# A change to a kernel

A Trainium2 kernel in Tile for eight cores. Each change is traced through the code before it is run; then its result is given, and at the end why.

## The inputs

From the reference program:

~~~python
D_MODEL = 2048
BATCH = 1
SEQ = 512
DEPTH = 1
EXPAND = 2
D_MIX = EXPAND * D_MODEL
W_CONV = D_MIX // 2
W_ATTN = D_MIX - W_CONV
HEAD_DIM = 128
N_HEADS = W_ATTN // HEAD_DIM
CONV_WIDTH = 31
Q_BLOCK = 128
LN_EPS = 1e-5
DN_ALPHA = (2.0 * DEPTH) ** 0.25
DN_BETA = (8.0 * DEPTH) ** -0.25
SPLIT_SIZES = (
    W_CONV,
    W_CONV,
    W_CONV,
    W_ATTN,
    W_ATTN,
    W_ATTN,
    N_HEADS,
    W_ATTN,
)
D_IN = sum(SPLIT_SIZES)
kernel_name = "hybrid_conformer_conv_fox_attn_deepnorm"
_drawn_inputs = setup_float32
def setup_float32(seed: int = 0) -> dict:
    key = jax.random.key(0)
    ks = jax.random.split(key, 12)
    x = jax.random.normal(ks[0], (BATCH, SEQ, D_MODEL), jnp.float32)
    w_in = jax.random.normal(ks[1], (D_MODEL, D_IN), jnp.float32) * D_MODEL ** -0.5
    b_small = 0.02 * jax.random.normal(ks[2], (D_IN,), jnp.float32)
    b_forget = 2.0 + 2.0 * jax.random.uniform(ks[3], (N_HEADS,), jnp.float32)
    f_off = sum(SPLIT_SIZES[:6])
    b_in = b_small.at[f_off:f_off + N_HEADS].set(b_forget)
    w_dw = jax.random.normal(ks[4], (CONV_WIDTH, W_CONV), jnp.float32) * CONV_WIDTH ** -0.5
    b_dw = 0.02 * jax.random.normal(ks[5], (W_CONV,), jnp.float32)
    g_conv_norm = 1.0 + 0.05 * jax.random.normal(ks[6], (W_CONV,), jnp.float32)
    b_conv_norm = 0.02 * jax.random.normal(ks[7], (W_CONV,), jnp.float32)
    w_out = jax.random.normal(ks[8], (D_MIX, D_MODEL), jnp.float32) * (D_MIX ** -0.5) * DN_BETA
    b_out = 0.02 * jax.random.normal(ks[9], (D_MODEL,), jnp.float32)
    g_post = 1.0 + 0.05 * jax.random.normal(ks[10], (D_MODEL,), jnp.float32)
    b_post = 0.02 * jax.random.normal(ks[11], (D_MODEL,), jnp.float32)
    return {"x": x, "w_in": w_in, "b_in": b_in, "w_dw": w_dw, "b_dw": b_dw,
            "g_conv_norm": g_conv_norm, "b_conv_norm": b_conv_norm,
            "w_out": w_out, "b_out": b_out, "g_post": g_post, "b_post": b_post}
def setup_float32(seed=0):
    import zlib
    import numpy as np
    out = dict(_drawn_inputs(seed))
    spreads = {}
    factors = {'b_dw': 8.0, 'g_conv_norm': 7.41, 'b_conv_norm': 28.145, 'b_out': 3.336, 'b_post': 2.912}
    for name, (base, spread) in spreads.items():
        noise = np.random.default_rng([zlib.crc32(name.encode()), seed]).standard_normal(out[name].shape)
        drawn = base * np.exp(spread * noise) if base else spread * noise
        out[name] = __import__('jax').numpy.asarray(drawn.astype(out[name].dtype))
    for name, factor in factors.items():
        out[name] = (out[name] * factor).astype(out[name].dtype)
    return out
def setup_inputs():
    return {k: jnp.asarray(v).astype(jnp.bfloat16) for k, v in setup_float32(0).items()}
~~~

## The kernel

This version passes the check below. Lines that stand in the diff are not repeated here, as marked.

~~~python
import math
import concourse.bass as bass
from concourse.libnrt import PhysicalAddress, get_dma_mask_from_physical, logical_to_physical_core_id
from concourse import mybir
F32 = mybir.dt.float32
BF16 = mybir.dt.bfloat16
ALU = mybir.AluOpType
ACTF = mybir.ActivationFunctionType
AX = mybir.AxisListType
ENG = mybir.EngineType
GROUPS = [list(range(8))]
ALL = ("core_a", "core_b", "hbm")
D = 2048
S = 512
EPS = 1e-5
ALPHA = 2.0 ** 0.25
SCALE = 1.0 / math.sqrt(128.0)
def input_shard_spec():
    return {
        "w_dw": (None, ALL),
        "b_dw": (ALL,),
        "g_conv_norm": (ALL,),
# ... lines 23 to 30 stand in the diff
    x, w_in, b_in = ins["x"], ins["w_in"], ins["b_in"]
    w_dw, w_out = ins["w_dw"], ins["w_out"]
    out = outs[0]
    x2 = x[0]
    with (
        tc.sbuf_pool(name="big", bufs=1) as big,
        tc.sbuf_pool(name="work", bufs=2) as work,
        tc.tile_pool(name="dram", bufs=1, space=bass.MemoryType.DRAM) as dpool,
        tc.psum_pool(name="ps", bufs=1) as ps,
    ):
        ident = big.tile([128, 128], BF16, name="ident")
# ... lines 42 to 49 stand in the diff
                                pattern=[[-1, 128]], channel_multiplier=1)
        tri = big.tile([128, 128], F32, name="tri")
        nc.gpsimd.memset(tri[:], 1.0)
        nc.gpsimd.affine_select(out=tri[:], in_=tri[:], compare_op=ALU.is_ge, fill=0.0, base=0,
# ... lines 54 to 61 stand in the diff
        nc.gpsimd.memset(inv8[:], 1.0 / D)
        sel_conv = big.tile([31, 4, 8], BF16, name="sel_conv")
# ... lines 64 to 78 stand in the diff
        pidp = nc.gpsimd.partition_id()
        xnt = big.tile([128, 4, D], BF16, name="xnt", tag="A")
# ... lines 81 to 95 stand in the diff
                nc.sync.dma_start(out=t[:, :, 256:258], in_=w3[:, :, bass.ds(pid * 2 + 12288, 2)])
        rows = big.tile([16, 256], BF16, name="rows")
        wd_sb = big.tile([31, 256], BF16, name="wd_sb")
        bvf = big.tile([128, 258], BF16, name="bvf")
        bsec = b_in[0:12288].rearrange("(s c) -> s c", c=2048)
        nc.gpsimd.dma_start(out=rows[0:6, :], in_=bsec[:, bass.ds(pidp * 256, 256)])
        nc.gpsimd.dma_start(out=rows[6:7, :], in_=b_in[bass.ds(pidp * 256 + 12304, 256)].unsqueeze(0))
# ... lines 103 to 112 stand in the diff
        nc.sync.dma_start(out=bvf[:, 0:256], in_=b_in[bass.ds(pid * 256 + 10240, 256)].partition_broadcast(128))
        nc.sync.dma_start(out=bvf[:, 256:258], in_=b_in[bass.ds(pid * 2 + 12288, 2)].partition_broadcast(128))
        load_w("q")
        load_w("k")
        load_w("ga")
        load_w("gc")
        wo = big.tile([128, 32, 256], BF16, name="wo")
# ... lines 120 to 128 stand in the diff
        sched.__enter__()
# ... lines 130 to 137 stand in the diff
                    kk = kg * 8 + j
                    nc.tensor.transpose(pt[:, j, :], xn[st][:, kk * 128:(kk + 1) * 128], ident[:])
# ... lines 140 to 168 stand in the diff
                if kk == 0:
                    box.append(mm_tile())
                p = box[0]
                nc.tensor.matmul(p[:], lhsT=W[name][:, kk, ct * 128:(ct + 1) * 128], rhs=xT[:, kk, :],
                                 start=kk == 0, stop=kk == 15)
                if kk == 15:
                    done(p)
            return [lambda kk=kk: step(kk) for kk in range(16)]
        def run(steps):
            for f in steps:
                f()
# ... lines 180 to 191 stand in the diff
                nc.scalar.activation(vb[:], pv[:], ACTF.Identity, bias=colv[:, ct, 0:1], scale=1.0)
# ... lines 193 to 200 stand in the diff
        vS = big.tile([128, 4, 256], BF16, name="vS")
        fl = big.tile([128, 2, 4], F32, name="fl")
        for st in range(4):
            p = mm_tile()
            for kk in range(16):
                nc.tensor.matmul(p[:, 0:258], lhsT=xT[:, kk, st * 128:(st + 1) * 128], rhs=W["v"][:, kk, :],
                                 start=kk == 0, stop=kk == 15)
            nc.vector.tensor_tensor(vS[:, st, :], p[:, 0:256], bvf[:, 0:256], ALU.add)
            nc.vector.tensor_tensor(fl[:, :, st], p[:, 256:258], bvf[:, 256:258], ALU.add)
        fa = big.tile([128, 8], F32, name="fa")
        fl2 = fl[:].rearrange("p h t -> p (h t)")
        nc.vector.scalar_tensor_tensor(fa[:], fl2, -1.0, fl2, ALU.mult, ALU.max)
        nc.scalar.activation(fa[:], fa[:], ACTF.Exp, scale=-1.0)
        nc.scalar.activation(fa[:], fa[:], ACTF.Ln, bias=1.0)
        lf = big.tile([128, 2, 4], F32, name="lf")
        nc.vector.scalar_tensor_tensor(lf[:].rearrange("p h t -> p (h t)"), fl2, 0.0, fa[:], ALU.min, ALU.subtract)
        lpre = big.tile([128, 2, 4], F32, name="lpre")
        nc.vector.memset(lpre[:], 0.0)
        for t in range(1, 4):
            nc.vector.tensor_tensor(lpre[:, :, t], lpre[:, :, t - 1], lf[:, :, t - 1], ALU.add)
        qT = big.tile([128, 2, S], BF16, name="qT")
        kT = big.tile([128, 2, S], BF16, name="kT")
        def q_done(h):
            return lambda p: nc.vector.tensor_scalar(qT[:, h, :], p[:], colv[:, h, 3:4], SCALE, ALU.add, ALU.mult)
        def k_done(h):
            return lambda p: nc.scalar.activation(kT[:, h, :], p[:], ACTF.Identity, bias=colv[:, h, 4:5], scale=1.0)
        run(proj_steps("q", 0, q_done(0)))
        pcum = ps.tile([8, 128], F32, name="pcum", tag="sm", bufs=1)
        nc.tensor.matmul(pcum[:], lhsT=lf[:].rearrange("p h t -> p (h t)"), rhs=tri[:], start=True, stop=False)
# ... lines 230 to 247 stand in the diff
        for ct in range(2):
            p = mm_tile()
            for b in range(8):
                for g4 in range(4):
                    g = ct * 4 + g4
                    nc.tensor.matmul(p[32 * g4:32 * g4 + 32, :], lhsT=wst[:, g * 8 + b, :],
                                     rhs=u4[:, g, 28 - 4 * b:28 - 4 * b + S], start=b == 0, stop=b == 7,
                                     tile_position=(0, 32 * g4))
# ... lines 256 to 261 stand in the diff
                t = work.tile([128, S], F32, name="tg")
                nc.scalar.activation(t[:], p[:], ACTF.Tanh, bias=hcol[:, ct, bi:bi + 1], scale=0.5)
                zb = work.tile([128, S], F32, name="vb")
                nc.scalar.activation(zb[:], p[:], ACTF.Identity, bias=colv[:, ct, bi:bi + 1], scale=1.0)
                g = big.tile([128, S], F32, name=f"g_{name}{ct}")
                nc.vector.scalar_tensor_tensor(g[:], t[:], 1.0, zb[:], ALU.add, ALU.mult)
                G[name, ct] = g
                if (name, ct) in after:
                    after[name, ct]()
            return f
        after = {}
        srow = big.tile([1, 2, 2, S], BF16, name="srow")
        srecv = big.tile([8, 2, 2, S], BF16, name="srecv")
        y = {}
        yg = {}
        yga = big.tile([128, 2, 8, S], BF16, name="yga", tag="A")
        ygc = big.tile([128, 2, 8, S], BF16, name="ygc")
        for i, nm in enumerate(("a0", "a1", "c0", "c1")):
            y[nm] = big.tile([128, S], BF16, name="y_" + nm)
            yg[nm] = (yga, ygc)[i // 2][:, i % 2]
        cctx = tc.collective(replica_groups=GROUPS, shared_outs=[srecv[:], yga[:], ygc[:]], sems=5, stream="y")
        cc = cctx.__enter__()
        def send_y(nm):
            sem = cc.sems[1 + list(yg).index(nm)]
# ... lines 286 to 293 stand in the diff
        def fl_(n):
            for _ in range(n):
                if fill:
                    fill.pop(0)()
        def conv_stats(i):
            src = (cb, cq)[i]
            p = ps.tile([128, S], F32, name="pS", tag="S", bufs=2)
            for ct in range(2):
                nc.tensor.matmul(p[0:1, :], lhsT=onesb[:], rhs=src[:, ct, :], start=ct == 0, stop=ct == 1)
# ... lines 303 to 320 stand in the diff
            nc.scalar.activation(var[:], var[:], ACTF.Exp, scale=-0.5)
            for ct in range(2):
# ... lines 323 to 335 stand in the diff
        st_ = {}
        def att_s(h, qb):
            nk = (qb + 1) * 128
            p = ps.tile([128, S], F32, name="pS", tag="S", bufs=2)
# ... lines 340 to 346 stand in the diff
            rs = work.tile([128, 1], F32, name="rs", bufs=3)
            nc.scalar.activation(pe[:, 0:nk], lg[:, 0:nk], ACTF.Exp, bias=mx[:], scale=1.0, accum_out=rs[:])
            nc.vector.tensor_scalar(rs[:], rs[:], 2.0, None, ALU.mult)
            nc.vector.reciprocal(rs[:], rs[:])
            nc.vector.tensor_scalar(pe[:, 0:nk], pe[:, 0:nk], rs[:], None, ALU.mult)
            st_[h, qb] = pe
        def att_pt(h, qb):
            pe = st_[h, qb]
            pt = ps.tile([128, 8, 128], BF16, name="pt", tag="tr", bufs=2)
            for kb in range(qb + 1):
                nc.tensor.transpose(pt[:, kb, :], pe[:, kb * 128:(kb + 1) * 128], ident[:])
            pts = work.tile([128, 4, 128], BF16, name="pts")
            nc.scalar.copy(pts[:, 0:qb + 1, :], pt[:, 0:qb + 1, :])
            st_[h, qb] = pts
        po = {}
        def att_pv(h, qb):
            nk = (qb + 1) * 128
            if qb == 0:
                po[h] = mm_tile()
            pts = st_[h, qb]
            for kb in range(qb + 1):
                nc.tensor.matmul(po[h][:, qb * 128:nk], lhsT=vS[:, kb, h * 128:(h + 1) * 128], rhs=pts[:, kb, :],
                                 start=kb == 0, stop=kb == qb)
# ... lines 370 to 383 stand in the diff
        att_s(0, 1)
        fl_(4)
        for i in range(2, 10):
            if i < 8:
                att_s(*SEQ[i])
            fl_(3)
            att_pt(*SEQ[i - 2])
# ... lines 391 to 402 stand in the diff
        cctx.__exit__(None, None, None)
        dummy = work.tile([1, 1], F32, name="dummy")
        nc.scalar.activation(dummy[:], y["c1"][0:1, 0:1], ACTF.Square)
# ... lines 406 to 412 stand in the diff
            if first:
                op[st] = mm_tile()
# ... lines 415 to 459 stand in the diff
                pa = PhysicalAddress.from_phys(phys0)
                if rank == 0:
                    total = 0
# ... lines 463 to 475 stand in the diff
                out_part(st, nm, first=i == 0)
# ... lines 477 to 503 stand in the diff
~~~

## The check

Each version is built for the chip and then run in the instruction-level simulator with its race detector on. The run must end, and the outputs must be finite and agree with the reference within bounds. A version can fail by a data race, a semaphore race, a deadlock, NaN or inf, wrong values, a read of memory that it has not written, or a refusal by the build. The simulator fills memory that was never written with NaN and refuses most reads of bytes that still belong to an earlier tile. Tile gives a tile its slot at its first write; tiles of one tag take their slots in the order in which the code first writes them, while other ready work may be reordered; a deadlock over slots is found when the kernel is built. The race detector takes semaphore waits and drains, with what follows from them, as order. Queue order serves between TensorE's matmuls and transposes, except in the row-tile case below; on another engine it does not order a compute instruction's write after an earlier compute instruction's read, whatever the distance. It also counts as data races, when nothing orders them, two engines on one PSUM bank and 32-partition quadrant, reads included; two matmuls from different row tiles of one tiling mode into one bank and quadrant; and two Pool instructions in which different Q7 cores both read or both write the same 16 partitions, the cores being counted from each operand's start partition. A wait on an engine's compute instruction covers its earlier compute instructions. Most reads of SBUF or PSUM bytes last written under another tensor's name are refused, padding included.

## Change 1, to the kernel above

~~~diff
--- before.py
+++ after.py
@@ -23,8 +23,6 @@
         "b_conv_norm": (ALL,),
         "w_out": (None, ALL),
         "b_out": (ALL,),
-        "g_post": (ALL,),
-        "b_post": (ALL,),
     }
 def kernel(tc, ins, outs):
     nc = tc.nc
@@ -42,8 +40,6 @@
         nc.gpsimd.memset(ident[:], 0.0)
         nc.gpsimd.affine_select(out=ident[:], in_=ident[:], compare_op=ALU.not_equal, fill=1.0, base=0,
                                 pattern=[[-1, 128]], channel_multiplier=1)
-        ident32 = big.tile([128, 128], F32, name="ident32")
-        nc.gpsimd.tensor_copy(ident32[:], ident[:])
         negmask = big.tile([128, 128], BF16, name="negmask")
         nc.gpsimd.memset(negmask[:], 0.0)
         nc.gpsimd.affine_select(out=negmask[:], in_=negmask[:], compare_op=ALU.is_ge, fill=-1e30, base=0,
@@ -54,8 +50,6 @@
                                 pattern=[[1, 128]], channel_multiplier=-1)
         ones32 = big.tile([128, 128], F32, name="ones32")
         nc.gpsimd.memset(ones32[:], 1.0)
-        neg1 = big.tile([8, 128], F32, name="neg1")
-        nc.gpsimd.memset(neg1[:], -1.0)
         onesb = big.tile([128, 1], BF16, name="onesb")
         nc.gpsimd.memset(onesb[:], 1.0)
         inv8 = big.tile([8, 128], BF16, name="inv8")
@@ -64,15 +58,6 @@
         nc.gpsimd.memset(sel_conv[:], 0.0)
         nc.gpsimd.affine_select(out=sel_conv[:], in_=sel_conv[:], compare_op=ALU.not_equal, fill=1.0, base=-30,
                                 pattern=[[1, 4], [4, 8]], channel_multiplier=1)
-        bdm = big.tile([8, 2, 4], F32, name="bdm")
-        nc.gpsimd.memset(bdm[:], 0.0)
-        nc.gpsimd.affine_select(out=bdm[:], in_=bdm[:], compare_op=ALU.not_equal, fill=1.0, base=0,
-                                pattern=[[-4, 2], [-1, 4]], channel_multiplier=1)
-        sel16 = big.tile([16, 2], F32, name="sel16")
-        nc.gpsimd.memset(sel16[:], 0.0)
-        for r in range(8):
-            nc.gpsimd.affine_select(out=sel16[:], in_=sel16[:], compare_op=ALU.not_equal, fill=1.0 / D, base=-2 * r,
-                                    pattern=[[-1, 2]], channel_multiplier=1)
         epsb = big.tile([128, 1], F32, name="epsb")
         nc.gpsimd.memset(epsb[:], EPS)
         pid = nc.sync.partition_id()
@@ -81,15 +66,18 @@
         xn = [xnt[:, i, :] for i in range(4)]
         def load_x(i):
             nc.sync.dma_start(out=xn[i], in_=x2[i * 128:(i + 1) * 128, :])
+        wu = big.tile([128, S], BF16, name="wu")
+        nc.vector.memset(wu[:], 0.0)
         OFF = dict(gv=0, gg=2048, gc=4096, q=6144, k=8192, v=10240, ga=12304)
         w3 = w_in[:, :].rearrange("(k p) c -> p k c", p=128)
         W = {}
-        def load_w(name, parts=2):
+        def load_w(name, parts=2, which=None):
             wd = 258 if name == "v" else 256
-            t = big.tile([128, 16, wd], BF16, name="w_" + name, tag="w", bufs=4)
-            W[name] = t
+            if name not in W:
+                W[name] = big.tile([128, 16, wd], BF16, name="w_" + name, tag="w", bufs=4)
+            t = W[name]
             n = 16 // parts
-            for j in range(parts):
+            for j in which or range(parts):
                 nc.sync.dma_start(out=t[:, j * n:(j + 1) * n, 0:256],
                                   in_=w3[:, j * n:(j + 1) * n, bass.ds(pid * 256 + OFF[name], 256)])
             if name == "v":
@@ -103,10 +91,12 @@
         for i, nm in enumerate(("b_dw", "g_conv_norm", "b_conv_norm")):
             nc.gpsimd.dma_start(out=rows[7 + i:8 + i, :], in_=ins[nm][:].unsqueeze(0))
         nc.gpsimd.dma_start(out=wd_sb[:], in_=w_dw[:, :])
-        load_x(0)
-        load_w("gg")
+        for hf in range(2):
+            nc.sync.dma_start(out=xn[0][:, hf * 1024:(hf + 1) * 1024], in_=x2[0:128, hf * 1024:(hf + 1) * 1024])
         load_x(1)
+        load_w("gg", 4, (0, 1))
         load_x(2)
+        load_w("gg", 4, (2, 3))
         load_x(3)
         load_w("gv")
         load_w("v")
@@ -120,9 +110,8 @@
         wo3 = w_out[:, :].rearrange("(k p) c -> p k c", p=128)
         for j in (2, 3, 0, 1):
             nc.sync.dma_start(out=wo[:, j * 8:(j + 1) * 8, :], in_=wo3[:, j * 8:(j + 1) * 8, :])
-        pvec = big.tile([128, 3, 256], BF16, name="pvec")
-        for i, nm in enumerate(("b_out", "g_post", "b_post")):
-            nc.sync.dma_start(out=pvec[:, i, :], in_=ins[nm][:].partition_broadcast(128))
+        pvec = big.tile([128, 256], BF16, name="pvec")
+        nc.sync.dma_start(out=pvec[:], in_=ins["b_out"][:].partition_broadcast(128))
         xr = big.tile([128, 4, 256], BF16, name="xr")
         nc.sync.dma_start(out=xr[:], in_=x2[:, bass.ds(pid * 256, 256)].rearrange("(t p) c -> p t c", p=128))
         sched = tc.manual_schedule(engines={ENG.PE})
@@ -130,8 +119,13 @@
         xT = big.tile([128, 16, S], BF16, name="xT", tag="B")
         def mm_tile():
             return ps.tile([128, S], F32, name="mm", tag="mm", bufs=3)
-        pgg = [mm_tile() for _ in range(2)]
-        for st in range(4):
+        def s_tile():
+            return ps.tile([128, S], F32, name="pS", tag="S", bufs=2)
+        warm = s_tile()
+        for _ in range(6):
+            nc.tensor.matmul(warm[:], lhsT=wu[:, 0:128], rhs=wu[:], start=True, stop=True)
+        pgg = [[mm_tile(), s_tile()] for _ in range(2)]
+        def x_tr(st):
             for kg in range(2):
                 pt = ps.tile([128, 8, 128], BF16, name="pt", tag="tr", bufs=2)
                 for j in range(8):
@@ -140,29 +134,41 @@
                 dst = xT[:, kg * 8:(kg + 1) * 8, st * 128:(st + 1) * 128]
                 nc.vector.tensor_copy(dst[:, 0:4, :], pt[:, 0:4, :])
                 nc.scalar.copy(dst[:, 4:8, :], pt[:, 4:8, :])
-            for ct in range(2):
-                for kk in range(16):
-                    nc.tensor.matmul(pgg[ct][:, st * 128:(st + 1) * 128], lhsT=W["gg"][:, kk, ct * 128:(ct + 1) * 128],
-                                     rhs=xT[:, kk, st * 128:(st + 1) * 128], start=kk == 0, stop=kk == 15)
+        def gg_mm(s0, s1, k0, k1):
+            for kk in range(k0, k1):
+                for ct in range(2):
+                    nc.tensor.matmul(pgg[ct][s0 // 256][:, s0 % 256:s0 % 256 + s1 - s0], lhsT=W["gg"][:, kk, ct * 128:(ct + 1) * 128],
+                                     rhs=xT[:, kk, s0:s1], start=kk == 0, stop=kk == 15)
+        x_tr(0)
+        x_tr(1)
+        gg_mm(0, 256, 0, 8)
+        x_tr(2)
+        gg_mm(256, 384, 0, 8)
+        gg_mm(0, 256, 8, 16)
+        gg_mm(256, 384, 8, 16)
+        x_tr(3)
+        gg_mm(384, 512, 0, 16)
         colv = big.tile([128, 2, 10], F32, name="colv")
         hcol = big.tile([128, 2, 10], F32, name="hcol")
-        for ct in range(2):
-            pc = ps.tile([128, 10], BF16, name="pc", tag="sm", bufs=1)
-            nc.tensor.transpose(pc[:], rows[0:10, ct * 128:(ct + 1) * 128], ident[0:10, 0:10])
-            nc.vector.tensor_copy(colv[:, ct, :], pc[:])
-        nc.vector.tensor_scalar(hcol[:], colv[:], 0.5, None, ALU.mult)
-        w4p = ps.tile([128, 8, 8], F32, name="w4p", tag="sm", bufs=1)
-        for j in range(4):
-            for g in range(8):
-                nc.tensor.matmul(w4p[32 * j:32 * j + 32, g, :], lhsT=wd_sb[:, 32 * g:32 * g + 32],
-                                 rhs=sel_conv[:, j, :], start=True, stop=True, tile_position=(0, 32 * j))
+        def col_vectors():
+            pc = ps.tile([128, 2, 10], BF16, name="pc", tag="sm", bufs=1)
+            for ct in range(2):
+                nc.tensor.transpose(pc[:, ct, :], rows[0:10, ct * 128:(ct + 1) * 128], ident[0:10, 0:10])
+            nc.vector.tensor_copy(colv[:], pc[:])
+            nc.vector.tensor_scalar(hcol[:], colv[:], 0.5, None, ALU.mult)
         w4 = big.tile([128, 64], F32, name="w4")
-        nc.vector.tensor_scalar(w4[:], w4p[:].rearrange("p a b -> p (a b)"), 0.5, None, ALU.mult)
         mask32 = big.tile([128, 32], F32, name="mask32")
-        nc.vector.tensor_reduce(mask32[:], ident[:].rearrange("p (j c) -> p c j", j=4), AX.X, ALU.add)
         wst = big.tile([128, 64, 32], BF16, name="wst")
-        nc.vector.tensor_tensor(wst[:], w4[:].unsqueeze(2).to_broadcast([128, 64, 32]),
-                                mask32[:].unsqueeze(1).to_broadcast([128, 64, 32]), ALU.mult)
+        def dw_weights():
+            w4p = ps.tile([128, 8, 8], F32, name="w4p", tag="sm", bufs=1)
+            for j in range(4):
+                for g in range(8):
+                    nc.tensor.matmul(w4p[32 * j:32 * j + 32, g, :], lhsT=wd_sb[:, 32 * g:32 * g + 32],
+                                     rhs=sel_conv[:, j, :], start=True, stop=True, tile_position=(0, 32 * j))
+            nc.vector.tensor_scalar(w4[:], w4p[:].rearrange("p a b -> p (a b)"), 0.5, None, ALU.mult)
+            nc.vector.tensor_reduce(mask32[:], ident[:].rearrange("p (j c) -> p c j", j=4), AX.X, ALU.add)
+            nc.vector.tensor_tensor(wst[:], w4[:].unsqueeze(2).to_broadcast([128, 64, 32]),
+                                    mask32[:].unsqueeze(1).to_broadcast([128, 64, 32]), ALU.mult)
         def proj_steps(name, ct, done):
             box = []
             def step(kk):
@@ -180,12 +186,15 @@
         u = big.tile([128, 2, 544], BF16, name="u")
         nc.gpsimd.memset(u[:, :, 0:32], 0.0)
         tg = []
-        for ct in range(2):
-            t = work.tile([128, S], F32, name="tg")
-            nc.scalar.activation(t[:], pgg[ct][:], ACTF.Tanh, bias=hcol[:, ct, 1:2], scale=0.5)
-            tg.append(t)
+        def glu_tanh():
+            for ct in range(2):
+                t = work.tile([128, S], F32, name="tg")
+                for hf in range(2):
+                    nc.scalar.activation(t[:, hf * 256:hf * 256 + 256], pgg[ct][hf][:, 0:256], ACTF.Tanh,
+                                         bias=hcol[:, ct, 1:2], scale=0.5)
+                tg.append(t)
         u_d = dpool.tile([256, 544], BF16, name="u_d")
-        u4 = big.tile([128, 8, 540], BF16, name="u4")
+        u4 = big.tile([128, 8, 540], BF16, name="u4", tag="U")
         def glu_done(ct):
             def f(pv):
                 vb = work.tile([128, S], F32, name="vb")
@@ -193,8 +202,13 @@
                 nc.vector.scalar_tensor_tensor(u[:, ct, 32:544], tg[ct][:], 1.0, vb[:], ALU.add, ALU.mult)
                 nc.gpsimd.dma_start(out=u_d[ct * 128:(ct + 1) * 128, :], in_=u[:, ct, :])
             return f
-        for ct in range(2):
-            run(proj_steps("gv", ct, glu_done(ct)))
+        steps = proj_steps("gv", 0, glu_done(0)) + proj_steps("gv", 1, glu_done(1))
+        run(steps[:8])
+        col_vectors()
+        glu_tanh()
+        run(steps[8:24])
+        dw_weights()
+        run(steps[24:])
         for j in range(4):
             nc.gpsimd.dma_start(out=u4[32 * j:32 * j + 32, :, :],
                                 in_=u_d[:, 4 - j:544 - j].rearrange("(g c) s -> c g s", c=32))
@@ -230,18 +244,12 @@
         nc.tensor.matmul(pcum[:], lhsT=lpre[:].rearrange("p h t -> p (h t)"), rhs=ones32[:], start=False, stop=True)
         cumr = big.tile([8, 128], F32, name="cumr")
         nc.vector.tensor_copy(cumr[:], pcum[:])
-        bds = []
-        for h in range(2):
-            bd = work.tile([8, 4, 128], F32, name="bd")
-            nc.vector.tensor_tensor(bd[:], cumr[:].unsqueeze(1).to_broadcast([8, 4, 128]),
-                                    bdm[:, h, :].unsqueeze(2).to_broadcast([8, 4, 128]), ALU.mult)
-            bds.append(bd)
+        cum_d = dpool.tile([8, 128], F32, name="cum_d")
+        nc.sync.dma_start(out=cum_d[:, :], in_=cumr[:])
+        cumb = big.tile([128, 2, S], F32, name="cumb")
+        nc.sync.dma_start(out=cumb[:].rearrange("p h s -> p (h s)"),
+                          in_=cum_d[:, :].rearrange("a b -> (a b)").partition_broadcast(128))
         run(proj_steps("k", 0, k_done(0)))
-        ncb = big.tile([128, 2, S], F32, name="ncb")
-        for h in range(2):
-            pn = ps.tile([128, S], F32, name="pS", tag="S", bufs=2)
-            nc.tensor.matmul(pn[:], lhsT=neg1[:], rhs=bds[h][:].rearrange("p t k -> p (t k)"), start=True, stop=True)
-            nc.scalar.copy(ncb[:, h, :], pn[:])
         c_sb = big.tile([128, 2, S], F32, name="c_sb")
         cb = big.tile([128, 2, S], BF16, name="cb")
         cq = big.tile([128, 2, S], BF16, name="cq")
@@ -256,6 +264,9 @@
             nc.scalar.activation(c_sb[:, ct, :], p[:], ACTF.Identity, bias=colv[:, ct, 7:8], scale=1.0)
             nc.scalar.activation(cq[:, ct, :], p[:], ACTF.Square, bias=colv[:, ct, 7:8], scale=1.0)
             nc.vector.tensor_copy(cb[:, ct, :], c_sb[:, ct, :])
+        gb = big.tile([128, 2, D], BF16, name="gb", tag="U")
+        for i, nm in enumerate(("g_post", "b_post")):
+            nc.sync.dma_start(out=gb[:, i, :], in_=ins[nm][:].partition_broadcast(128))
         G = {}
         def gate_done(name, ct, bi):
             def f(p):
@@ -286,8 +297,6 @@
             inc = cc.remote_dma_broadcast_einops(yg[nm], y[nm][:], remote_sem=sem, repeat="R p s -> S p R s")
             cc.wait_inc(sem, inc, acquire=[yg[nm]])
         fill = []
-        fill += proj_steps("q", 1, q_done(1))
-        fill += proj_steps("k", 1, k_done(1))
         for nm, bi in (("ga", 6), ("gc", 2)):
             for ct in range(2):
                 fill += proj_steps(nm, ct, gate_done(nm, ct, bi))
@@ -303,18 +312,18 @@
             nc.scalar.copy(srow[:, 0, i, :], p[0:1, :])
             nc.vector.tensor_tensor(srow[:, 1, i, :], p[0:1, :], srow[:, 0, i, :], ALU.subtract)
         cn = {}
-        def conv_norm():
-            pm = ps.tile([128, S], F32, name="pS", tag="S", bufs=2)
+        mean = big.tile([128, S], F32, name="mean")
+        msq = big.tile([128, S], F32, name="msq")
+        var = big.tile([128, S], F32, name="var")
+        def conv_norm_a():
+            pm = s_tile()
             for i in range(2):
                 nc.tensor.matmul(pm[:], lhsT=inv8[:], rhs=srecv[:, i, 0, :], start=i == 0, stop=i == 1)
-            pe2 = ps.tile([128, S], F32, name="pS", tag="S", bufs=2)
+            pe2 = s_tile()
             for i in range(2):
                 nc.tensor.matmul(pe2[:], lhsT=inv8[:], rhs=srecv[:, i, 1, :], start=i == 0, stop=i == 1)
-            mean = big.tile([128, S], F32, name="mean")
             nc.scalar.copy(mean[:], pm[:])
-            msq = big.tile([128, S], F32, name="msq")
             nc.scalar.activation(msq[:], pm[:], ACTF.Square)
-            var = big.tile([128, S], F32, name="var")
             nc.vector.tensor_tensor(var[:], pe2[:], msq[:], ALU.subtract)
             nc.vector.tensor_scalar(var[:], var[:], 0.0, EPS, ALU.max, ALU.add)
             nc.scalar.activation(var[:], var[:], ACTF.Ln)
@@ -323,13 +332,15 @@
                 d = c_sb[:, ct, :]
                 nc.gpsimd.tensor_tensor(d, d, mean[:], ALU.subtract)
                 nc.gpsimd.tensor_tensor(d, d, var[:], ALU.mult)
-                t = work.tile([128, S], F32, name="tg")
-                nc.scalar.activation(t[:], d, ACTF.Tanh, bias=hcol[:, ct, 9:10], scale=hcol[:, ct, 8:9])
-                zb = work.tile([128, S], F32, name="vb")
-                nc.scalar.activation(zb[:], d, ACTF.Identity, bias=colv[:, ct, 9:10], scale=colv[:, ct, 8:9])
-                t2 = big.tile([128, S], F32, name=f"cn{ct}")
-                nc.vector.scalar_tensor_tensor(t2[:], t[:], 1.0, zb[:], ALU.add, ALU.mult)
-                cn[ct] = t2
+        def conv_norm_b(ct):
+            d = c_sb[:, ct, :]
+            t = work.tile([128, S], F32, name="tg")
+            nc.scalar.activation(t[:], d, ACTF.Tanh, bias=hcol[:, ct, 9:10], scale=hcol[:, ct, 8:9])
+            zb = work.tile([128, S], F32, name="vb")
+            nc.scalar.activation(zb[:], d, ACTF.Identity, bias=colv[:, ct, 9:10], scale=colv[:, ct, 8:9])
+            t2 = big.tile([128, S], F32, name=f"cn{ct}")
+            nc.vector.scalar_tensor_tensor(t2[:], t[:], 1.0, zb[:], ALU.add, ALU.mult)
+            cn[ct] = t2
         def y_conv(ct):
             nc.vector.scalar_tensor_tensor(y[f"c{ct}"][:], cn[ct][:], 0.25, G["gc", ct][:], ALU.mult, ALU.mult)
             send_y(f"c{ct}")
@@ -340,7 +351,7 @@
             nc.tensor.matmul(p[:, 0:nk], lhsT=qT[:, h, qb * 128:nk], rhs=kT[:, h, 0:nk], start=True, stop=False)
             nc.tensor.matmul(p[:, qb * 128:nk], lhsT=ident[:], rhs=negmask[:], start=False, stop=True)
             lg = work.tile([128, S], F32, name="lg")
-            nc.vector.tensor_tensor(lg[:, 0:nk], p[:, 0:nk], ncb[:, h, 0:nk], ALU.add)
+            nc.vector.tensor_tensor(lg[:, 0:nk], p[:, 0:nk], cumb[:, h, 0:nk], ALU.subtract)
             mx = work.tile([128, 1], F32, name="mx")
             nc.vector.tensor_reduce(mx[:], lg[:, 0:nk], AX.X, ALU.max, negate=True)
             pe = work.tile([128, S], BF16, name="pe", bufs=3)
@@ -370,14 +381,19 @@
         def y_attn(h):
             nc.vector.tensor_tensor(y[f"a{h}"][:], po[h][:], G["ga", h][:], ALU.mult)
             send_y(f"a{h}")
-        fl_(8)
+        q1 = proj_steps("q", 1, q_done(1))
+        run(q1[:8])
         conv_stats(0)
         conv_stats(1)
         inc = cc.remote_dma_broadcast_einops(srecv[:].rearrange("p a b s -> p (a b s)"),
                                              srow[:].rearrange("p a b s -> p (a b s)"),
                                              remote_sem=cc.sems[0], repeat="R p c -> S (R p) c")
         cc.wait_inc(cc.sems[0], inc, acquire=[srecv[:]])
-        fl_(8)
+        run(q1[8:])
+        k1 = proj_steps("k", 1, k_done(1))
+        run(k1[:8])
+        conv_norm_a()
+        run(k1[8:])
         SEQ = [(h, qb) for h in range(2) for qb in range(4)]
         att_s(0, 0)
         fl_(4)
@@ -391,12 +407,10 @@
             fl_(3)
             att_pv(*SEQ[i - 2])
             if i == 5:
-                fl_(1)
                 y_attn(0)
-            if i == 4:
-                conv_norm()
+            if i in (6, 7):
+                conv_norm_b(i - 6)
         y_attn(1)
-        fl_(80 - 73)
         y_conv(0)
         fl_(200)
         y_conv(1)
@@ -406,7 +420,7 @@
         nc.scalar.activation(dummy[:], dummy[:], ACTF.Sqrt)
         tres = big.tile([128, 4, 256], F32, name="tres")
         for st in range(4):
-            nc.vector.scalar_tensor_tensor(tres[:, st, :], xr[:, st, :], ALPHA, pvec[:, 0, :], ALU.mult, ALU.add)
+            nc.vector.scalar_tensor_tensor(tres[:, st, :], xr[:, st, :], ALPHA, pvec[:], ALU.mult, ALU.add)
         KBASE = dict(a0=16, a1=17, c0=0, c1=1)
         op = {}
         def out_part(st, nm, first=False, last=False):
@@ -415,45 +429,17 @@
             for R in range(8):
                 nc.tensor.matmul(op[st][:, 0:256], lhsT=yg[nm][:, R, st * 128:(st + 1) * 128],
                                  rhs=wo[:, KBASE[nm] + 2 * R, :], start=first and R == 0, stop=last and R == 7)
-        strow = big.tile([2, 4, 128], F32, name="strow")
-        strecv = [big.tile([16, 128], F32, name=f"strecv{st}") for st in range(4)]
-        fin = big.tile([128, 4, 7, 256], BF16, name="fin", tag="B")
-        nc.gpsimd.memset(fin[:], 0.0)
-        o = [big.tile([128, 256], BF16, name=f"o{st}") for st in range(4)]
-        tctx = tc.collective(replica_groups=GROUPS, shared_outs=[t[:] for t in strecv] + [fin[:]], sems=8, stream="t")
+        fin = big.tile([128, 4, 8, 130], F32, name="fin", tag="B")
+        tctx = tc.collective(replica_groups=GROUPS, shared_outs=[fin[:]], sems=4, stream="t")
         ct_ = tctx.__enter__()
-        rr = {}
+        def rv(st, r):
+            return fin[:, st, r, 0:128].bitcast(BF16)
         def tail_a(st):
-            r = work.tile([128, 256], F32, name="r", bufs=4)
-            stats = work.tile([128, 2], F32, name="stats", bufs=4)
-            nc.vector.scalar_tensor_tensor(r[:], op[st][:, 0:256], 1.0, tres[:, st, :], ALU.mult, ALU.add,
-                                           accum_out=stats[:, 0:1])
+            nc.vector.scalar_tensor_tensor(rv(st, 0), op[st][:, 0:256], 1.0, tres[:, st, :], ALU.mult, ALU.add,
+                                           accum_out=fin[:, st, 0, 128:129])
             sq = work.tile([128, 256], F32, name="sq")
-            nc.scalar.activation(sq[:], r[:], ACTF.Square, accum_out=stats[:, 1:2])
-            rr[st] = (r, stats)
-        def tail_b(st):
-            r, stats = rr[st]
-            pst = ps.tile([2, 128], F32, name="pst", tag="sm", bufs=1)
-            nc.tensor.transpose(pst[:], stats[:], ident32[:])
-            nc.vector.tensor_copy(strow[:, st, :], pst[:])
-            inc = ct_.remote_dma_broadcast_einops(strecv[st][:], strow[:, st, :], remote_sem=ct_.sems[st],
-                                                  repeat="R p c -> S (R p) c")
-            ct_.wait_inc(ct_.sems[st], inc, acquire=[strecv[st][:]])
-        def tail_c(st):
-            r, _ = rr[st]
-            pms = ps.tile([128, 2], F32, name="pms", tag="sm", bufs=1)
-            nc.tensor.matmul(pms[:], lhsT=strecv[st][:], rhs=sel16[:], start=True, stop=True)
-            ms = work.tile([128, 2], F32, name="ms")
-            nc.vector.tensor_copy(ms[:], pms[:])
-            a = work.tile([128, 256], F32, name="a")
-            rstd = work.tile([128, 1], F32, name="rstd")
-            nc.vector.scalar_tensor_tensor(rstd[:], ms[:, 0:1], ms[:, 0:1], ms[:, 1:2], ALU.mult, ALU.subtract)
-            nc.vector.tensor_scalar(rstd[:], rstd[:], 0.0, -1.0, ALU.min, ALU.mult)
-            nc.scalar.activation(rstd[:], rstd[:], ACTF.Sqrt, bias=epsb[:])
-            nc.vector.scalar_tensor_tensor(a[:], r[:], ms[:, 0:1], pvec[:, 1, :], ALU.subtract, ALU.mult)
-            nc.vector.reciprocal(rstd[:], rstd[:])
-            nc.vector.scalar_tensor_tensor(o[st][:], a[:], rstd[:], pvec[:, 2, :], ALU.mult, ALU.add)
-            sem = ct_.sems[4 + st]
+            nc.scalar.activation(sq[:], rv(st, 0), ACTF.Square, accum_out=fin[:, st, 0, 129:130])
+            sem = ct_.sems[st]
             for arm in tc.SwitchCoreId([ENG.Pool], n=128):
                 rank = arm.logical % 8
                 phys0 = logical_to_physical_core_id(arm.logical - rank, arm.node_id_4, trn_type="TRN2")
@@ -463,13 +449,42 @@
                     for r2 in range(1, 8):
                         ph = logical_to_physical_core_id(arm.logical + r2, arm.node_id_4, trn_type="TRN2")
                         total += bin(get_dma_mask_from_physical(ph, phys0)).count("1")
-                    ct_.wait_inc(sem, total, acquire=[fin[:]])
+                    if st == 0:
+                        ct_.wait_entry_barrier(synchronizes=[])
+                    ct_.wait_inc(sem, total, acquire=[fin[:, st, 1:8, :]])
                 else:
-                    ct_.remote_dma(fin[:, st, rank - 1, :], o[st][:], remote_sem=sem, pid=pa.pnc, routing_id=pa.rid,
-                                   dma_engine_mask=get_dma_mask_from_physical(arm.pa.phys, phys0))
-        def store(st):
-            nc.sync.dma_start(out=out[0, st * 128:(st + 1) * 128, 0:256], in_=o[st][:])
-            nc.sync.dma_start(out=out[0, st * 128:(st + 1) * 128, 256:2048], in_=fin[:, st, :, :].rearrange("p r c -> p (r c)"))
+                    ct_.remote_dma(fin[:, st, rank, :], fin[:, st, 0, :], remote_sem=sem, pid=pa.pnc,
+                                   routing_id=pa.rid, dma_engine_mask=get_dma_mask_from_physical(arm.pa.phys, phys0))
+        def norm(st):
+            tot = work.tile([128, 2], F32, name="tot")
+            nc.vector.tensor_reduce(tot[:], fin[:, st, :, 128:130].rearrange("p r j -> p j r"), AX.X, ALU.add)
+            ms = work.tile([128, 2], F32, name="ms")
+            nc.vector.tensor_scalar(ms[:], tot[:], 1.0 / D, None, ALU.mult)
+            rstd = work.tile([128, 1], F32, name="rstd")
+            nc.vector.scalar_tensor_tensor(rstd[:], ms[:, 0:1], ms[:, 0:1], ms[:, 1:2], ALU.mult, ALU.subtract)
+            nc.vector.tensor_scalar(rstd[:], rstd[:], 0.0, -1.0, ALU.min, ALU.mult)
+            nc.scalar.activation(rstd[:], rstd[:], ACTF.Sqrt, bias=epsb[:])
+            nc.vector.reciprocal(rstd[:], rstd[:])
+            nmr = work.tile([128, 1], F32, name="nmr")
+            nc.vector.scalar_tensor_tensor(nmr[:], ms[:, 0:1], -1.0, rstd[:], ALU.mult, ALU.mult)
+            o = work.tile([128, D], BF16, name="o")
+            for c in range(4):
+                r = fin[:, st, 2 * c:2 * c + 2, 0:128].bitcast(BF16)
+                oc = o[:, c * 512:(c + 1) * 512].rearrange("p (r f) -> p r f", r=2)
+                g = gb[:, 0, c * 512:(c + 1) * 512].rearrange("p (r f) -> p r f", r=2)
+                b = gb[:, 1, c * 512:(c + 1) * 512].rearrange("p (r f) -> p r f", r=2)
+                if c == 3:
+                    a = work.tile([128, 2, 256], F32, name="a")
+                    nc.vector.scalar_tensor_tensor(a[:], r, ms[:, 0:1], g, ALU.subtract, ALU.mult)
+                    nc.vector.scalar_tensor_tensor(oc, a[:], rstd[:], b, ALU.mult, ALU.add)
+                else:
+                    t = work.tile([128, 2, 256], BF16, name="t")
+                    nc.scalar.activation(t[:], r, ACTF.Identity, bias=nmr[:], scale=rstd[:])
+                    nc.vector.tensor_tensor(t[:], t[:], g, ALU.mult)
+                    nc.vector.tensor_tensor(oc, t[:], b, ALU.add)
+                if c % 2:
+                    nc.sync.dma_start(out=out[0, st * 128:(st + 1) * 128, (c - 1) * 512:(c + 1) * 512],
+                                      in_=o[:, (c - 1) * 512:(c + 1) * 512])
         ORD = ("a0", "a1", "c0", "c1")
         for st in (0, 1):
             for i, nm in enumerate(ORD[:3]):
@@ -477,27 +492,13 @@
         for st in (0, 1):
             out_part(st, "c1", last=True)
             tail_a(st)
-        for i, nm in enumerate(ORD):
-            out_part(2, nm, first=i == 0, last=i == 3)
-            if i == 0:
-                tail_b(0)
-                tail_b(1)
-            if i == 2:
-                tail_c(0)
-                store(0)
-                tail_c(1)
-                store(1)
-        tail_a(2)
-        for i, nm in enumerate(ORD):
-            out_part(3, nm, first=i == 0, last=i == 3)
-            if i == 0:
-                tail_b(2)
-            if i == 2:
-                tail_c(2)
-                store(2)
-        tail_a(3)
-        tail_b(3)
-        tail_c(3)
-        store(3)
+        for st in (2, 3):
+            for i, nm in enumerate(ORD):
+                out_part(st, nm, first=i == 0, last=i == 3)
+            if st == 2:
+                norm(0)
+            tail_a(st)
+            norm(st - 1)
+        norm(3)
         tctx.__exit__(None, None, None)
         sched.__exit__(None, None, None)
~~~

### Trace

1. The diff in order.
- Shard spec: `g_post` and `b_post` lose their entries, so they arrive whole.
- Constants `ident32`, `neg1`, `bdm`, `sel16` go; `wu` (1024 B) comes.
- `load_w` gains `which`; `x` and `gg` loads are interleaved.
- `pvec` shrinks to `b_out`.
- Six warm-up matmuls go to an "S" tile; `pgg` becomes four tiles (tags "mm" and "S").
- `col_vectors`, `glu_tanh`, `dw_weights` move among the `gv` steps (tag "sm").
- `u4` gets tag "U", later shared by `gb`.
- `ncb` becomes `cumb`, through DRAM `cum_d`.
- `q`1 and `k`1 leave `fill`; `conv_norm` is split.
- Tail: `fin` becomes [128,4,8,130] F32 in tag "B"; its memset goes; statistics travel with the rows; `norm` replaces `tail_b`, `tail_c`, `store`.

2. Weight loads. `load_w("gg", 4, (0, 1))` gives n=4 and fills k-tiles 0-7; `(2, 3)` fills 8-15 of the same tile, because `if name not in W` guards creation. `gg_mm(0, 256, 0, 8)` needs only 0-7. The "w" order stays gg, gv, v, q, k, ga, gc over 4 slots; k waits for gg's reads, none of which follows k. Closed.

3. PSUM. Tags: mm 3, S 2, tr 2, sm 1, eight banks. "S" first writes: `warm`, `pgg[0][1]`, `pgg[1][1]`. The third needs `warm` released, and `warm` has no access after its six matmuls. `wu` is memset whole before them. Closed.

4. Does `start` in a shared bank destroy a partial sum? Columns 0:256 of `pgg[ct][0]` run kk 0-7, then 8-15, with no other group in that bank. In `pgg[ct][1]`, `gg_mm(256, 384, 0, 8)` writes columns 0:128 and `gg_mm(256, 384, 8, 16)` finishes them. Only then does `gg_mm(384, 512, 0, 16)` start columns 128:256. The Trainium skill's PSUM page states that `first_mm` clears bits of the whole bank, not data; the earlier group is finished, so its sums remain. `glu_tanh` reads `[:, 0:256]` of each half, all written. Closed.

5. `gv` interleaving. `steps[:8]` is ct 0, kk 0-7, in the third mm slot. `col_vectors` writes `colv` and `hcol`, then `glu_tanh` fills `tg`. `steps[8:24]` ends ct 0 (reading `tg[0]`) and opens ct 1 in a slot freed by `glu_tanh`. The last eight end ct 1. `dw_weights` writes `wst` before the convolution. The two transposes into `pc` have 10 two-byte columns each at byte offsets 0 and 20: even length and 4-byte aligned. Closed.

6. `cumb`. Row a = 4h+t of `cumr` flattens to h·512 + t·128 + b, which is `cumb[:, h, s]`. The sign is right: `ncb` held the negative and was added; `cumb` is subtracted. Tile tracks the DRAM tile's write and read. Correct.

7. `gb` in "U": 2·2048·2 = 8192 B against `u4`'s 8·540·2 = 8640 B. Its first write stands after the convolution matmuls, the last readers of `u4`. Both halves are loaded before `norm`, under its own name. Closed.

8. Fill counts. `fill` now holds 64 steps: ga0, ga1, gc0, gc1. Eight are run before the loop; each trip has the printed `fl_(3)` before `att_pt` and another before `att_pv`, six in all (lines 391-402 are partly out of sight). At i=5, 8+24 = 32, so ga0 is there for `y_attn(0)`. After i=9, 56, so gc0 (48) is there for `y_conv(0)`; `fl_(200)` finishes gc1. `cn[0]` and `cn[1]` come at i=6 and 7. `q1` and `k1` run before heads h=1. `conv_norm_a` reads `srecv` after its `wait_inc`; all cores send before that point in PE order. Closed.

9. Space in the tail. Added: `o` 8192, `t` 2048, growth of `a` 2048, `wu` 1024, "B" +256, small scalars. Removed: `r` 4096, `bd` 4096, `strow`, `strecv` and the old `o` about 2048 each, `ident32`, `neg1`, part of `pvec` about 2 KiB. The change is about nil or negative.

10. Tail layout. `rv(st, r)` is 128 F32 words viewed as 256 BF16; words 128 and 129 hold sum and sum of squares. The accumulator outputs are F32 in SBUF. `norm` divides the totals by 2048 and forms sqrt(max(E[r²]-m², 0)+eps); the reciprocal and `nmr` = -m·rstd agree. On core 0 the columns land in order of rank, so output columns are right.

11. Who writes `fin[:, st, 1:8, :]` before `norm` reads it? On every core `tail_a` writes `fin[:, st, 0, :]` only. On rank 0 the seven others write slots 1-7 and `ct_.wait_inc(sem, total, acquire=[fin[:, st, 1:8, :]])` covers them. On ranks 1-7 the arm is `ct_.remote_dma(fin[:, st, rank, :], fin[:, st, 0, :], ..., pid=pa.pnc, ...)`, with `pa` built from `phys0`: the destination is on core 0.

12. Does `norm` run on ranks 1-7? Its call stands outside `SwitchCoreId`, with no condition: `norm(0)`, `norm(st - 1)`, `norm(3)`. Its first line is `nc.vector.tensor_reduce(tot[:], fin[:, st, :, 128:130]...)`, which spans r = 0 to 7. For rank 3, st=0, only r=0 has been written; r=1 to 7 have no local writer and no core sends there. The scale and add loop likewise reads slots 2c and 2c+1.

13. What lies in those bytes? `fin` shares "B" with `xT`. `xT` is 16·512·2 = 16384 B per partition; `fin` is 4·8·130·4 = 16640 B. For st=0, r=1 the statistics are at bytes 520+512 = 1032 to 1039, within `xT`'s last-written range. So the bytes were last written under `xT`'s name. The last part, st=3, r=7 (bytes 16120 to 16639), runs past `xT`.

14. Could something else initialise them? The old code had `nc.gpsimd.memset(fin[:], 0.0)`, which covered cores 1-7 when `store` read the whole of `fin`; the diff removes it. The collective's `shared_outs=[fin[:]]` names a buffer that others may write, and `srecv` and `yga` need no memset because a broadcast fills them on every core. Here the send is to core 0 only. The finding stands: a refused read on cores 1-7.

15. Remaining: four semaphores, one per st, each waited once for `total`. `ct_.wait_entry_barrier(synchronizes=[])` is on rank 0 for st 0 only; what it orders in the builder is not visible. `op` tiles: three mm slots, with `op[3]` taking a slot released by `tail_a(0)`. No cycle is seen.

16. Weighing. The entry barrier is an uncertain point. The read in `norm(0)` on ranks 1-7 is certain on every schedule and comes at the first `tensor_reduce` of `fin`. The check refuses most reads of bytes last written under another tensor's name before any value can go wrong. The forecast is a read of another tile's data, unless the simulator counts a remote destination as locally written.

Verdict before the run: it reads memory that it has not written, or goes out of bounds (chance of passing: 23 in 100).

### Result

The version read memory that it had not written, or went out of bounds.

~~~text
concourse.bass_interp.WorkerFailure: Worker process crashed during simulation: 2 (exit code 1), 3 (exit code 1), 4 (exit code 1), 5 (exit code 1), 6 (exit code 1), 7 (exit code 1), 8 (exit code 1)
Worker 2 raised RuntimeError: Attempt to read data for sbuf tensor fin_1073 (id: 125) accessed memory that's potentially conflicting with
- xT_189 (line 119, id: 29)
(The other workers' errors are in this exception's `raised`, and on stderr.)
~~~

## Trying a fix

Steps 12 to 14 found it: `fin_1073` (id 125) is refused over `xT_189` (id 29), raised by worker 2, with 3 to 8 crashing too: seven workers, matching ranks 1-7. One repair is to write their slots locally before the collective opens; the dropped memset does, keeping the new tail.

~~~diff
--- before.py
+++ after.py
@@ -431,4 +431,5 @@
                                  rhs=wo[:, KBASE[nm] + 2 * R, :], start=first and R == 0, stop=last and R == 7)
         fin = big.tile([128, 4, 8, 130], F32, name="fin", tag="B")
+        nc.gpsimd.memset(fin[:], 0.0)
         tctx = tc.collective(replica_groups=GROUPS, shared_outs=[fin[:]], sems=4, stream="t")
         ct_ = tctx.__enter__()
~~~

The memset covers all 16640 bytes of `fin` per partition, so on ranks 1-7 `norm` reads zeros in slots 1 to 7 and stays finite. It needs no space. It stands before `tctx` opens, as in the passing kernel, so core 0's ready signal should follow it; a remote write racing with it is the new risk. The rank 0 path of `norm` and the entry barrier may hide a second fault, since the run stopped early. Passing is likelier than not. Chance of passing: 83 in 100.

The patched version passed the check.

The run confirms that the restored memset ends the refusal and that no second fault shows in the check; the patched version was not run on a chip. The patch cures the fault for the check and takes back only the removal of the memset; on cores 1 to 7 it puts zeros in slots that no core fills, and it leaves core 0's finished rows as they were. A memset of `fin[:, :, 1:8, :]` would be a narrower place to mend, since `tail_a` writes all of r = 0; no run tested it.

## Why change 1 failed

The rule comes from the check's text: most reads of SBUF or PSUM bytes last written under another tensor's name are refused. Before the change `nc.gpsimd.memset(fin[:], 0.0)` wrote the whole of `fin` on every core, so the old `store` read zeros where no send had arrived. Core 0 has complete rows without it, since its reads of slots 1 to 7 wait for the count that `wait_inc` announces; the other cores' output rows stay meaningless.

On a chip. Only the checker objects to this; by the code and the pages no harm to the result on a chip follows (not run).

The trace in hindsight. Steps 11 to 14 decided it, and they hold, the offsets of step 13 included.

One slip is step 8's parenthesis, that lines 391-402 are partly out of sight: the diff prints them whole, so the second `fl_(3)` is in sight and the count of six a trip stands on printed code.

Step 15 rests partly on the unseen action of `wait_entry_barrier`. The patched version's pass settles, for the check only, that neither space, the barrier nor the fill counts fail.

To carry over. When a change deletes a memset of a buffer that remote sends fill, list for each core which parts are written there, and compare that with all that this core reads, in code outside the per-core arms as well.
